# A change to a kernel

A Trainium2 kernel in raw Bass. Each change is traced through the code before it is run; then its result is given, and at the end why.

## The inputs

From the reference program:

~~~python
D_MODEL = 2048
BATCH = 1
SEQ = 512
DEPTH = 2
CHUNK = 64
HEAD_DIM = 64
D_MIX = D_MODEL
A_HEADS = (D_MIX // 2) // HEAD_DIM
A_WIDTH = A_HEADS * HEAD_DIM
A_LEFT_CHUNKS = 8
A_BAND = (A_LEFT_CHUNKS + 1) * CHUNK
MAX_REL_DIST = 128
B_HEADS = (D_MIX - A_WIDTH) // HEAD_DIM
B_WIDTH = B_HEADS * HEAD_DIM
B_KV_HEADS = max(1, B_HEADS // 8)
B_KV_WIDTH = B_KV_HEADS * HEAD_DIM
B_WINDOW = 128
B_BAND_CHUNKS = max(1, B_WINDOW // CHUNK)
B_BAND = B_BAND_CHUNKS * CHUNK
ROPE_THETA = 10000.0
EPS = 1e-6
NEG = -1e30
COL_SIZES = [A_WIDTH, A_WIDTH, A_WIDTH, A_WIDTH, B_WIDTH, B_KV_WIDTH, B_KV_WIDTH, B_WIDTH]
D_IN = sum(COL_SIZES)
SPLITS = [int(v) for v in np.cumsum(COL_SIZES)[:-1]]
kernel_name = "hybrid_chunked_relbias_swa_sink_gated"
_drawn_inputs = setup_inputs
def setup_inputs(seed: int = 0) -> dict:
    key = jax.random.key(seed)
    ks = jax.random.split(key, 8)
    x = jax.random.normal(ks[0], (BATCH, SEQ, D_MODEL), jnp.float32)
    norm_g = 1.0 + 0.02 * jax.random.normal(ks[1], (DEPTH, D_MODEL), jnp.float32)
    w_in = jax.random.normal(ks[2], (DEPTH, D_MODEL, D_IN), jnp.float32) * (D_MODEL ** -0.5)
    a_rel_bias = 0.1 * jax.random.normal(ks[3], (DEPTH, A_HEADS, 2 * MAX_REL_DIST + 1), jnp.float32)
    b_sinks = 0.5 * jax.random.normal(ks[4], (DEPTH, B_HEADS), jnp.float32)
    w_out = jax.random.normal(ks[5], (DEPTH, D_MIX, D_MODEL), jnp.float32) * (D_MIX ** -0.5)
    final_norm_g = 1.0 + 0.02 * jax.random.normal(ks[6], (D_MODEL,), jnp.float32)
    return {"x": x, "norm_g": norm_g, "w_in": w_in, "a_rel_bias": a_rel_bias,
            "b_sinks": b_sinks, "w_out": w_out, "final_norm_g": final_norm_g}
def setup_inputs(seed=0):
    import zlib
    import numpy as np
    out = dict(_drawn_inputs(seed))
    spreads = {}
    factors = {'norm_g': 8.0, 'a_rel_bias': 8.0, 'b_sinks': 8.0, 'final_norm_g': 2.79}
    for name, (base, spread) in spreads.items():
        noise = np.random.default_rng([zlib.crc32(name.encode()), seed]).standard_normal(out[name].shape)
        drawn = base * np.exp(spread * noise) if base else spread * noise
        out[name] = __import__('jax').numpy.asarray(drawn.astype(out[name].dtype))
    for name, factor in factors.items():
        out[name] = (out[name] * factor).astype(out[name].dtype)
    return out
~~~

## The kernel

This version passes the check below. Parts that the changes do not touch are left out, as marked.

~~~python
from contextlib import ExitStack
import numpy as np
import concourse.bass as bass
from concourse import mybir
F32 = mybir.dt.float32
F32R = mybir.dt.float32r
ALU = mybir.AluOpType
ACT = mybir.ActivationFunctionType
P = 128
SEQ = 512
D_MODEL = 2048
DEPTH = 2
# ... lines 13 to 25 left out
PAIRS = A_WIDTH // P
PTS = 4
KC = KT // PTS
A_SLOTS = 4 * PAIRS
IN_TILES = (4 * A_WIDTH + 2 * B_WIDTH + 2 * KV_WIDTH) // P
OUT_TILES = D_MODEL // P
TILES = IN_TILES + OUT_TILES
E_A = 8
UNITS_B = PAIRS // 2
E_B = 4
STEPS_B = UNITS_B * E_B
E_LAYER = PAIRS * E_A + STEPS_B
V_LAYER = PAIRS + 1
ROPES = PAIRS + 1
ROWS_IN, ROWS_OUT = PTS - 1, 3
ROWS_LAYER = ROWS_IN + ROWS_OUT
SUM_FIRST = 2
SUM_END = (OUT_TILES // 2, OUT_TILES // 2 - 1)
SUM_K = 5
CHUNKS = (("s", 0), ("s", 1), ("s", 2), ("s", 3), ("s", 4), ("p", 0), ("p", 1), ("p", 2))
BLOCKS = 7 * P
PLAIN = 4 * P
N_PLAIN = KT // 2 - SUM_K
SUM_PLACES = 3
SUM_TURNS = tuple(len(range(p, SUM_K, SUM_PLACES)) for p in range(SUM_PLACES))
# ... lines 51 to 66 stand in the diff
TILES_B = (("q", 2), ("q", 3), ("g", 0), ("q", 4), ("q", 5), ("g", 1), ("q", 6), ("q", 7),
           ("g", 2), ("g", 3), ("g", 4), ("g", 5), ("g", 6), ("g", 7))
POINTS_B = PTS * len(TILES_B)
Q_AT = (12, 24, 38)
GATED_AT = (16, 25, 37, 41, 45, 49, 55, 57)
N_SET = 4
WARM = 17
X_TILES = (1, 1, 2, 2, 2, 4, 4)
X_FIRST = tuple(sum(X_TILES[:c]) for c in range(len(X_TILES)))
EXT = 640
PT_STEP = 384
PT_A = 1664
Q_B = 2048
ARENA = SEQ * 2 + 2 * PT_A
N_CONST = 6
def trunk(nc, xT, w, rb, sinks, gains, cos, sin, eye, flip, ext, xs, ys, out):
    with ExitStack() as ctx:
        def sb(name, shape, dt=F32):
            return ctx.enter_context(nc.sbuf_tensor(name, shape, dt))
        def bank(name):
            return ctx.enter_context(nc.psum_tensor(name, [P, SEQ], F32))
        def sem(name):
            return ctx.enter_context(nc.semaphore(name))
# ... lines 90 to 105 left out
        temp = sb("temp", [P, 7, SEQ])
# ... lines 107 to 123 left out
        t_q, t_k, t_sw, t_ot, t_gate, t_graw, t_cos = (temp[:, i, :] for i in range(7))
# ... lines 125 to 127 left out
        acc = [t_graw, t_gate]
# ... lines 129 to 176 left out
        proj_done = sem("proj_done")
        rows_done = sem("rows_done")
        part_done = sem("part_done")
        proj_free = sem("proj_free")
# ... lines 181 to 193 left out
        k_done = sem("k_done")
# ... lines 195 to 242 left out
        def tile0(L):
            return L * TILES
# ... lines 245 to 248 left out
        def step_a(L, a):
            return L * E_LAYER + a * E_A
        def step_b(L, n):
            return L * E_LAYER + (n + PAIRS * E_A)
        def out_b(L, n):
            return L * (4 * PAIRS) + (n + 2 * PAIRS)
        def tile_b(T, kind, b):
            return T + (A_SLOTS + 4 + TILES_B.index((kind, b)))
        def queries_tile(T, b):
            return T + (A_SLOTS + 1 + b) if b < 2 else tile_b(T, "q", b)
# ... lines 259 to 268 left out
        def att_a(L, a):
            return pair_a(L, a), L * V_LAYER + a, step_a(L, a)
        def xy_tile(j):
            if isinstance(j, int):
# ... lines 273 to 295 left out
        LAST_O = tile0(LAST) + IN_TILES
# ... lines 297 to 334 left out
        def in_place(i):
            kind, n = IN_CHUNKS[i]
# ... lines 337 to 346 left out
        def in_passed(eng, L, u, j):
            half, i = divmod(j, 8)
            if i == 7:
                eng.wait_ge(proj_done, tile0(L) + (u * 4) + (2 * half + 3))
            else:
                eng.wait_ge(in_done, L * (IN_PAIRS * 7 + PTS - 1) + (u * 14 + (half * 7 + i + PTS - 14)))
# ... lines 353 to 369 left out
        def _(sp):
# ... lines 371 to 387 left out
            def load_residual(L, j, par):
                with sp.If(L < 1):
                    rows = xT[:, j, :] if isinstance(j, int) else xT[:, bass.ds(j, 1), :].rearrange("p o s -> p (o s)")
# ... lines 391 to 404 left out
            def load_place(l, o, i, lows):
                n = tile0(l) + IN_TILES + 2 * o
# ... lines 407 to 412 left out
            def load_out(l):
# ... lines 414 to 427 left out
                n = tile0(l) + IN_TILES + 2 * SUM_END[l]
# ... lines 429 to 437 left out
            def load_in(T, L, u, j):
# ... lines 439 to 441 left out
                kind, c = IN_CHUNKS[i]
# ... lines 443 to 476 left out
            with sp.Fori(0, DEPTH) as L:
                T = tile0(L)
# ... lines 479 to 499 left out
                for s in range(2):
                    sp.wait_ge(w_lo_done, (T + A_SLOTS) * PTS + (s - 1))
                    sp.dma_start(w_raw[:, s, :], w_v[bass.ds(T * P + (A_SLOTS + s) * P, P), :]).then_inc(w_in[s], 16)
                load_strips(L, PAIRS - 1)
                sp.wait_ge(proj_done, T + (A_SLOTS + 1))
# ... lines 505 to 507 left out
                for s in range(4):
                    prefetch(T + A_SLOTS, s)
                    if s > 0:
                        swap(L, s - 1, T + (A_SLOTS + s - 1), t_q if s == 2 else t_k)
                for s in range(len(TILES_B)):
                    prefetch(T + (A_SLOTS + 4), s)
# ... lines 514 to 538 left out
        def _(pe):
# ... lines 540 to 568 left out
            def scores_a(g, v, e0, e):
                h, i = divmod(e, QT)
                if e == 0:
                    pe.wait_ge(q_done, g + 1)
                    pe.wait_ge(k_done, v + 1)
                if e >= 1:
                    pe.wait_ge(biased, e0 + e)
                n = (i + 1) * P
                dst = ps_s[0][:, 0:n]
                qs = q_st[:, h, i * P:(i + 1) * P]
                if i == 0:
                    both = ps_s[0][:, 0:2 * P].rearrange("p (w c) -> p w c", w=2)
                    pe.matmul(both, qs, k_st[:, :, h, 0:P], start=True, stop=True).then_inc(s_done, 1)
                    return
                pe.matmul(dst, qs, k_hi2[:, h, 0:n], start=True, stop=False)
                pe.matmul(dst, qs, k_lo2[:, h, 0:n], start=False, stop=True).then_inc(s_done, 1)
            def turn_a(e0, e):
                i = e % QT
                pe.wait_ge(normed, e0 + (e + 1))
                if e >= 1:
                    pe.wait_ge(pt_done, e0 + e)
# ... lines 590 to 593 left out
            def values_a(g, v, e0, h):
# ... lines 595 to 598 left out
                pe.wait_ge(pt_done, e0 + (h + 1) * QT)
# ... lines 600 to 606 left out
            def scores_b(L, n):
# ... lines 608 to 610 left out
                if n == 0:
                    pe.wait_ge(k_done, L * V_LAYER + V_LAYER)
# ... lines 613 to 622 left out
                pe.wait_ge(pt_done, step_b(L, n) - 1)
                for j, c, keys in blocks(n):
                    for r in range(2):
                        c0 = j * 256 + r * P
                        mm = pe.transpose(ps_t[n % 2][:, c0:c0 + P], probs[:, n % 2, c0:c0 + P], eye_sb[:, :])
                mm.then_inc(turned, 1)
            def values_b(L, n):
                kv = n // E_B // 2
                if n == 0:
                    pe.wait_ge(v_done, L * V_LAYER + V_LAYER)
                else:
                    pe.wait_ge(o_sum, out_b(L, n) - 1)
                pe.wait_ge(pt_done, step_b(L, n) + 1)
                for j, c, keys in blocks(n):
                    v = v_own if c % 2 or c == 0 else v_shift
                    for part in range(2):
                        mm = pe.matmul(ps_o[n % 2][:, j * 256:(j + 1) * 256], v[:, kv, c // 2, :],
                                       pt_b[part][:, n % 2, j * 256:(j + 1) * 256], start=part == 0, stop=part == 1,
                                       skip_group_check=True)
                mm.then_inc(o_done, 1)
            def attend(att, p):
                g, v, e0 = att
                if p in PV_A:
# ... lines 646 to 653 stand in the diff
                for n in at_point(point, TURN_AT):
                    turn_b(L, n)
                for n in at_point(point, 0):
                    scores_b(L, n)
            def unit(T, att):
                for s in range(4):
                    wait_bank(T, s)
# ... lines 661 to 667 stand in the diff
                (c1, c2), (pa, pb) = in_banks(pair)
                (c11, c12), (c21, _) = left_right(c1), left_right(c2)
                (p1, p6), (p5, p7) = left_right(pa), left_right(pb)
                h_hi = [left_right(act_hi[:, 2 * n + r, :]) for r in range(2)]
                h_lo = [left_right(act_lo[:, 2 * n + r, :]) for r in range(2)]
                t_hi = [left_right(h_sum(0, 2 * n + r)) for r in range(2)]
                t_lo = [left_right(h_sum(1, 2 * n + r)) for r in range(2)]
                pe.wait_ge(h_sum_lo, (L * IN_SUM_K + n + 1) * 2)
                products = ((c11, W12, h_hi[1][0], h_lo[1][0]), (c12, S4, h_hi[1][1], h_lo[1][1]),
                            (c21, W22, t_hi[1][0], t_lo[1][0]), (p1, W11, h_hi[0][0], h_lo[0][0]),
                            (p5, S1, t_hi[0][0], t_lo[0][0]), (p6, S2, t_hi[1][1], t_lo[1][1]),
                            (p7, S3, t_hi[0][1], t_lo[0][1]))
                for dst, b, hi, lo in products:
                    first = n == 0 and b in (W11, S1)
                    last = n == IN_SUM_K - 1 and dst not in (c11, c12, c21)
                    wh = in_block(hi_f, i, b)
                    pe.matmul(dst, wh, hi, start=first, stop=False, skip_group_check=True)
                    pe.matmul(dst, wh, lo, start=False, stop=False, skip_group_check=True)
                    mm = pe.matmul(dst, in_block(lo_f, i, b), hi, start=False, stop=last, skip_group_check=True)
                mm.then_inc(in_done, 1)
            def plain_products_in(pair, i, j):
                (c1, c2), _ = in_banks(pair)
                first = in_place(i).start
                for r, dst in enumerate((c1[:, :], c2[:, :])):
                    for k in range(2):
                        row = 2 * IN_SUM_K + 2 * j + k
                        cols = slice(first + (2 * r + k) * P, first + (2 * r + k + 1) * P)
                        last = j == KT // 2 - IN_SUM_K - 1 and k == 1
                        pe.matmul(dst, hi_f[:, cols], act_hi[:, row, :], start=j == 0 and k == 0, stop=False, skip_group_check=True)
                        pe.matmul(dst, hi_f[:, cols], act_lo[:, row, :], start=False, stop=False, skip_group_check=True)
                        mm = pe.matmul(dst, lo_f[:, cols], act_hi[:, row, :], start=False, stop=last, skip_group_check=True)
                if last:
                    mm.then_inc(proj_done, 2)
                else:
                    mm.then_inc(in_done, 1)
# ... lines 703 to 716 stand in the diff
                        sum_products_in(L, p // 8, i, n)
                    else:
                        plain_products_in(p // 8, i, n)
            def phase_b(L, T):
                B = T + (A_SLOTS + 4)
                for s in range(len(TILES_B)):
                    wait_bank(B, s)
                    for pt in range(PTS):
                        point = s * PTS + pt
                        attend_b(L, point)
                        if point == 1:
                            turn_v(B)
                        project(B, s, pt, count=rows_done if POINTS_B - PTS <= point < POINTS_B - 1 else None)
            def mean_square(L):
                pe.wait_ge(presum, L * 2 + 2)
                for t in range(QT):
                    mm = pe.matmul(ps_s[0][:, t:t + 1], acc[1][:, t * P:(t + 1) * P], ones_sb[:, 0:1],
                                   start=t == 0, stop=t == QT - 1, skip_group_check=True)
                mm.then_inc(ms_done, 1)
            def mean_square_half(h):
                sources = ((acc[1], presum, LAST * 2 + 3), (sq[0], half_sq, h * 2 + 1), (sq[1], half_sq, h * 2 + 2))
                for n, (src, ready, count) in enumerate(sources):
# ... lines 739 to 799 left out
            def sum_pair(L, o):
                pe.wait_ge(x_ready, (L + 1) * KT + 2 * o - 2)
                for i, (kind, n) in enumerate(CHUNKS):
                    if kind == "s" and o == SUM_FIRST:
                        pe.wait_ge(y_sum_lo, (L * SUM_K + n + 1) * 2)
                    pe.wait_ge(w_lo_done, (tile0(L) + IN_TILES + 2 * o) * PTS + i + 1)
# ... lines 806 to 820 left out
            for L in range(DEPTH):
                T = tile0(L)
# ... lines 823 to 837 left out
                unit(T + A_SLOTS, att_a(L, PAIRS - 1))
# ... lines 839 to 866 left out
        def _(act):
            def copy(dst, src, scale=1.0):
                return nc.scalar.activation(dst, src, ACT.Copy, scale=scale)
            def split_w(T, s, c, freed=None):
# ... lines 871 to 874 left out
                elif c == 0 or freed is not None:
# ... lines 876 to 907 left out
            def hi_p(g, e0, e):
                if e == QT:
                    act.wait_ge(o_done, g * 2 + 1)
                act.wait_ge(turned, e0 + (e + 1))
# ... lines 912 to 918 left out
            def softmax_a(e0, e, other):
                n = (e % QT + 1) * P
                row = probs[:, e % 2, 0:n]
                act.wait_ge(biased, e0 + (e + 1))
                nc.scalar.activation(row, row, ACT.Exp, bias=nmax[:, e % 2, 0:1], scale=-1.0,
                                     accum_out=psum_e[:, e % 2, 0:1]).then_inc(exp_done, 1)
                other()
                act.wait_ge(rden_done, e0 + (e + 1))
                copy(row, row, scale=rden[:, e % 2, 0:1]).then_inc(normed, 1)
            def softmax_b(L, n, other):
# ... lines 929 to 932 left out
                other()
# ... lines 934 to 936 left out
                        b = j * 2 + r
                        row = probs[:, n % 2, b * P:b * P + keys]
                        nc.scalar.activation(row, row, ACT.Exp, bias=nmax[:, n % 2, b:b + 1], scale=-1.0,
                                             accum_out=psum_e[:, n % 2, b:b + 1])
                for r in range(2):
                    last = nc.scalar.activation(sink_e[:, n % 2, r::2], nmax[:, n % 2, r::2], ACT.Exp,
                                                bias=psink_now[:, r:r + 1])
                last.then_inc(exp_done, 1)
            def half_out(g, h):
                act.wait_ge(o_done, g * 2 + (h + 1))
                copy(t_ot[64 * h:64 * h + 64, :], ps_o[h][64 - 64 * h:128 - 64 * h, :]).then_inc(o_half, 1)
            def half_out_b(L, n):
                act.wait_ge(o_done, out_b(L, n) + 1)
                for h in range(2):
                    last = copy(t_halves(n, slice(64 * h, 64 * h + 64)), out_cols(n, slice(64 - 64 * h, P - 64 * h), h))
                last.then_inc(o_half, 1)
            def gate(tile, dst):
                act.wait_ge(proj_free, tile + 1)
                nc.scalar.activation(dst, t_graw, ACT.Tanh).then_inc(tanh_done, 1)
            def attend(att, p, other=lambda: None):
                g, v, e0 = att
                if p in TURN_A:
# ... lines 959 to 966 stand in the diff
                for n in at_point(point, VALUES_AT):
                    half_out_b(L, n)
                for n in at_point(point, TURN_AT):
                    hi_p_b(L, n)
                scores = at_point(point, 0)
                for n in scores:
                    softmax_b(L, n, other)
                if not scores:
                    other()
            def square(L, j, half, par):
                act.wait_ge(x_ready, L * KT + (j + 1))
                act.wait_ge(acc_done[par], L * (KT // 2 - par) + half)
                nc.scalar.activation(sq[par], xy_tile(j), ACT.Square).then_inc(sq_done, 1)
            def scale_h(L, half):
                if half == 0:
                    act.wait_ge(h_lo_done, L * KT + KT)
                    if L > 0:
                        act.wait_ge(x_stored, 16 * OUT_TILES)
                for k in range(IN_SUM_K * half, IN_SUM_K * half + IN_SUM_K):
                    nc.scalar.activation(xy[:, k, :], xy[:, k, :], ACT.Copy,
                                         scale=gain_sb[:, L * KT + k:L * KT + k + 1]).then_inc(h_scaled, 1)
            def hi_h_sums(L, n):
# ... lines 989 to 998 left out
            def hi_place(l, o, i):
# ... lines 1000 to 1004 left out
                if i == 2 or i < 2 and o == SUM_FIRST:
                    act.wait_ge(proj_done, tile0(l) + IN_TILES + 2 * o + (i == 2))
                elif i < 2:
                    act.wait_ge(multiplied, nth(l, o - 1) * 7 + (4, 5)[i])
                elif i in (3, 4, 7):
                    act.wait_ge(multiplied, nth(l, o) * 7 + {3: 1, 4: 2, 7: 3}[i])
                copy(hi_f[:, place(i)], raw_f[:, place(i)]).then_inc(w_hi_done, 1)
            def out_sums(l):
# ... lines 1013 to 1025 left out
                        hi_place(l, o + 1, 0)
                    act.wait_ge(x_ready, (l + 1) * KT + 2 * o)
                    act.wait_ge(multiplied, nth(l, o) * 7 + 5)
                    copy(w1[:, 0:SEQ // 2], sum_banks(o)[1][0][:, 0:SEQ // 2]).then_inc(p1_copied, 1)
                    if o + 1 < SUM_END[l]:
                        hi_place(l, o + 1, 1)
                n = tile0(l) + IN_TILES + 2 * SUM_END[l]
                act.wait_ge(w_in[0], n * 8 + 16)
                for c in range(PTS):
                    copy(w_hi[:, 0, chunk(c)], w_raw[:, 0, chunk(c)]).then_inc(w_hi_done, 1)
            def hi_in(T, L, u, j):
                i = j % 8
                kind, n = IN_CHUNKS[i]
                if kind == "s":
                    act.wait_ge(in_wsum, (pair_in(L, u, j) * IN_SUM_K + (n + 1)) * 4)
                else:
                    act.wait_ge(in_raw[IN_PLACE[i]], raw_count(L, u, j))
                in_passed(act, L, u, j - 4)
                copy(hi_f[:, in_place(i)], raw_f[:, in_place(i)]).then_inc(w_hi_done, 1)
            def hi_next(T, L, c):
                if c == 0:
                    act.wait_ge(w_in[0], T * 8 + 16)
                in_passed(act, L, PAIRS - 1, 12 + c)
# ... lines 1049 to 1073 stand in the diff
                for s in range(4):
# ... lines 1075 to 1083 stand in the diff
                if kind == "a_first":
                    if p == 12:
                        hi_q(lambda: act.wait_ge(proj_free, T + 1), g)
# ... lines 1087 to 1093 stand in the diff
            def phase_b(L, T, points, split):
                for point in points:
                    if point == 0:
                        hi_q_b(L, 1, t_k)
                    attend_b(L, point, lambda: split(point))
                    if point == 1:
                        hi_v_b(L * V_LAYER + PAIRS)
                    if point in Q_AT:
                        for i in range(2):
                            hi_q_b(L, Q_AT.index(point) * 2 + 2 + i, t_queries(i))
                    if point and point % PTS == 0:
                        kind, b = TILES_B[point // PTS - 1]
                        if kind == "g":
                            gate(tile_b(T, "g", b), t_gate)
            def load_table(column):
                copy(scrap[:, column:column + 1], eps_sb[:, :])
            def root(L):
                act.wait_ge(ms_done, L + 1)
                nc.scalar.activation(r_cols[:, :], ps_s[0][:, 0:QT], ACT.Sqrt, scale=1.0 / D_MODEL,
                                     bias=eps_sb[:, 0:1]).then_inc(sqrt_done, 1)
            def split_first(n, c, whole):
                act.wait_ge(w_first[n][c], whole if c == PTS - 1 else 16)
                copy(w_hi[:, n % 2, chunk(c)], w_raw[:, n % 2, chunk(c)]).then_inc(w_hi_done, 1)
# ... lines 1117 to 1127 left out
            for L in range(DEPTH):
                T = tile0(L)
                load_table(1)
                for c in range(PTS):
# ... lines 1132 to 1135 left out
                    elif L > 0:
                        act.wait_ge(proj_done, T + 1)
                    for k in range(c * KC, (c + 1) * KC):
                        if L < 1:
                            if k in X_FIRST:
                                act.wait_ge(x_in[X_FIRST.index(k)], 16)
                                act.sem_inc(x_ready, X_TILES[X_FIRST.index(k)])
# ... lines 1143 to 1168 left out
                for s in (2, 3):
                    for pt in range(PTS):
# ... lines 1171 to 1175 left out
                        elif pt > 0:
                            hi_in(T, L, 1, pt - 1)
                        if p in (8, 9):
                            scale_h(L, p - 8)
                        if p in (10, 11, 14, 15):
                            hi_h_sums(L, (10, 11, 14, 15).index(p))
# ... lines 1182 to 1185 left out
                unit(T + A_SLOTS, L, att_a(L, PAIRS - 1), ("b", None))
# ... lines 1187 to 1202 left out
                def weights(point):
                    split_w(T + (A_SLOTS + 4), point // PTS + 1, point % PTS)
# ... lines 1205 to 1260 left out
        def _(dve):
# ... lines 1262 to 1274 left out
            def lo_q(g):
                dve.wait_ge(q_hi_done, g + 1)
                for h in range(2):
                    own, other = slice(64 * h, 64 * h + 64), slice(64 - 64 * h, 128 - 64 * h)
                    dst = q_st[other, h, :].rearrange("p (t c) -> p t c", t=QT)
# ... lines 1280 to 1283 left out
            def lo_q_b(L, b, t):
                dve.wait_ge(q_hi_done, pair_b(L, b) + 1)
                for h in range(2):
                    own, other = slice(64 * h, 64 * h + 64), slice(64 - 64 * h, 128 - 64 * h)
                    last = low(q_b[other, b % 2, :, h, :], t[own, :].rearrange("p (n c) -> p n c", c=CHUNK),
                               q_b[own, b % 2, :, h, :].bitcast(F32), SCALE)
                last.then_inc(q_done, 1)
            def lo_k(v):
# ... lines 1292 to 1296 left out
                last.then_inc(k_done, 1)
# ... lines 1298 to 1310 left out
            def bias_a(v, i0, e0, e):
                v2 = i0 * 2
                n = (e % QT + 1) * P
                if e == 0:
                    dve.wait_ge(strips_in, i0 * 32 + 32)
                dve.wait_ge(s_done, e0 + (e + 1))
                carry_wait(dve)
                bias = strips[:, e // QT, SEQ - n:SEQ]
                if e % QT == 0:
                    low_part = probs[:, e % 2, P:2 * P]
                    nc.vector.tensor_tensor(low_part, ps_s[0][:, P:2 * P], bias, ALU.add).then_inc(low_biased, 1)
                    dve.wait_ge(low_biased, v2 + (e // QT + 1))
                    carry_wait(dve)
                    bias = low_part
                nc.vector.tensor_tensor_reduce(
                    out=probs[:, e % 2, 0:n], in0=ps_s[0][:, 0:n], in1=bias,
                    scale=-1.0, scalar=LOWEST, op0=ALU.add, op1=ALU.min,
                    accum_out=nmax[:, e % 2, 0:1]).then_inc(biased, 1)
# ... lines 1329 to 1341 left out
            def invert(e0, e):
                dve.wait_ge(exp_done, e0 + (e + 1))
                nc.vector.reciprocal(rden[:, e % 2, 0:1], psum_e[:, e % 2, 0:1]).then_inc(rden_done, 1)
# ... lines 1345 to 1358 left out
            def lo_p(e0, e):
                dve.wait_ge(pt_hi_done, e0 + (e + 1))
# ... lines 1361 to 1380 left out
            def sum_halves(g, h, tile, k):
                dve.wait_ge(o_half, g * 2 + (h + 1))
                rows, other = slice(64 * h, 64 * h + 64), slice(64 - 64 * h, 128 - 64 * h)
                nc.vector.tensor_tensor(xy_rows(rows, tile), ps_o[h][rows, :], t_ot[rows, :], ALU.add).then_inc(o_join, 1)
                y = xy_rows(rows, tile)[:, SEQ - P:SEQ]
                parts = [ps_o[1 - h][half, w * P:(w + 1) * P] for half in (rows, other) for w in range(2)]
                for n, part in enumerate(parts):
                    dve.wait_ge(o_join, (k + h) * 4 + (n + 1))
                    nc.vector.tensor_tensor(y, part, y, ALU.add).then_inc(o_join if n < 3 else o_sum, 1)
            def xy_rows(rows, j):
                if isinstance(j, int):
                    return xy[rows, j, :]
                return xy[rows, bass.ds(j, 1), :].rearrange("p o s -> p (o s)")
            def gated(g, tile):
                dve.wait_ge(o_sum, g * 2 + 2)
                dve.wait_ge(gate_done, g + 1)
                nc.vector.tensor_tensor(xy_tile(tile), xy_tile(tile), t_gate, ALU.mult).then_inc(y_done, 1)
            def gated_b(L, b):
                dve.wait_ge(o_sum, out_b(L, b // 2 * E_B + E_B))
                dve.wait_ge(gate_done, pair_b(L, b) + 1)
                nc.vector.tensor_tensor(xy_tile(PAIRS + b), xy_tile(PAIRS + b), t_gate, ALU.mult).then_inc(y_done, 1)
            def gate(g):
                dve.wait_ge(tanh_done, g + 1)
                nc.vector.scalar_tensor_tensor(out=t_gate, in0=t_gate, scalar=1.0, in1=t_graw, op0=ALU.add,
                                               op1=ALU.mult).then_inc(gate_done, 1)
            def take_sinks(L, D):
                col = L * PAIRS + 2 * D
                nc.vector.tensor_copy(nsink_now[:, :], nsink[:, bass.ds(col, 2)]).then_inc(sink_copied, 1)
                nc.vector.tensor_copy(psink_now[:, :], psink[:, bass.ds(col, 2)]).then_inc(sink_copied, 1)
# ... lines 1410 to 1417 stand in the diff
                    h = PV_A.index(p)
                    sum_halves(g, h, tile, (L * PAIRS + ab) * 2)
# ... lines 1420 to 1427 stand in the diff
                for n in at_point(point, VALUES_AT):
                    sum_halves_b(L, n)
                for n in at_point(point, TURN_AT):
                    lo_p_b(L, n)
                for n in at_point(point, 0):
                    bias_b(L, n)
            def duties(T, L, p, nxt):
                kind, g, v = nxt
                if kind == "a_first":
                    if p == 12:
                        dve.wait_ge(ext_out, 16)
                        take(T, 0, t_q, ps=ps_t[0])
                        take(T, 1, t_k, ps=ps_o[1])
                        take(T, 2, t_graw, 0.5, ps=ps_o[0])
                    if p == 13:
                        lo_q(g)
                    if p == 14:
                        lo_k(v)
                if kind == "b":
                    if p == 4:
# ... lines 1448 to 1456 stand in the diff
            def lo_in(T, j):
                dve.wait_ge(w_hi_done, T * PTS + (j + 1))
                i = j % 8
                low(lo_f[:, in_place(i)], raw_f[:, in_place(i)], hi_f[:, in_place(i)].bitcast(F32)).then_inc(w_lo_done, 1)
            def lo_next(T, c):
                dve.wait_ge(w_hi_done, T * PTS + (c + 1))
                low(w_lo[:, 0, chunk(c)], w_raw[:, 0, chunk(c)], w_hi[:, 0, chunk(c)].bitcast(F32)).then_inc(w_lo_done, 1)
            def sum_of_products_in(L, u, p):
                q = pair_in(L, u, p)
                done = q * 4 + 4
                (p1, p6), (p5, p7) = (left_right(b) for b in in_banks(p // 8)[1])
                (w1l, w1r), (w2l, w2r) = left_right(in_w1), left_right(in_w2)
                dve.wait_ge(in_copied, q + 1)
                nc.vector.tensor_tensor(w2r, p6, w1l, ALU.add).then_inc(in_summed, 1)
                dve.wait_ge(in_summed, done + 1)
                nc.vector.tensor_tensor(w2l, p7, w2r, ALU.add).then_inc(in_summed, 1)
                nc.vector.tensor_tensor(w1r, p5, w2r, ALU.add).then_inc(in_summed, 1)
                dve.wait_ge(in_summed, done + 3)
                nc.vector.tensor_tensor(w2r, p5, w2l, ALU.add).then_inc(in_summed, 1)
            def take_pair(T, L, u, pair, dsts):
                q = pair_in(L, u, pair * 8)
                dve.wait_ge(proj_done, T + (2 * pair + 3))
                dve.wait_ge(in_summed, q * 4 + 8)
                rows = list(zip(in_banks(pair)[0], (in_w1, in_w2), dsts))
                for bank_of, row, (dst, scale) in rows:
                    nc.vector.tensor_tensor(dst, bank_of[:, :], row, ALU.add).then_inc(rows_added, 1)
                for n, (bank_of, row, (dst, scale)) in enumerate(rows):
                    dve.wait_ge(rows_added, q * 2 + (2 * L + n + 3))
                    nc.vector.scalar_tensor_tensor(out=dst, in0=dst, scalar=scale, in1=rstd[:, :], op0=ALU.mult, op1=ALU.mult
                                                   ).then_inc(proj_free, 1)
# ... lines 1487 to 1511 stand in the diff
                for j in (2 * n, 2 * n + 1):
# ... lines 1513 to 1526 stand in the diff
                B = T + (A_SLOTS + 4)
                for point in points:
                    if point == 0:
                        dve.wait_ge(q_done, pair_b(L, 1))
                        take(B, -1, t_v)
                        lo_q_b(L, 1, t_k)
                    elif point % PTS == 0 and point <= POINTS_B:
                        s = point // PTS - 1
                        kind, b = TILES_B[s]
                        if kind == "g":
                            take(B, s, t_graw, 0.5)
                        else:
                            take(B, s, t_queries(b))
                    attend_b(L, point)
                    split(point)
                    if point == 1:
                        lo_v_b(L * V_LAYER + PAIRS)
                    for i in range(2):
                        if point - i in Q_AT:
                            lo_q_b(L, Q_AT.index(point - i) * 2 + 2 + i, t_queries(i))
                    if point % PTS == 1 and 1 < point <= POINTS_B + 1:
                        kind, b = TILES_B[point // PTS - 1]
                        if kind == "g":
                            gate(pair_b(L, b))
                    if point in GATED_AT:
                        gated_b(L, GATED_AT.index(point))
# ... lines 1553 to 1585 left out
            def lo_place(l, o, i):
                dve.wait_ge(w_hi_done, (tile0(l) + IN_TILES + 2 * o) * PTS + i + 1)
# ... lines 1588 to 1602 left out
            def add_products(l, o):
                dve.wait_ge(proj_done, tile0(l) + IN_TILES + 2 * o + 3)
# ... lines 1605 to 1609 left out
            def out_sums(l):
                O = tile0(l) + IN_TILES
# ... lines 1612 to 1666 left out
            def sum_odd(L, j, half, src=sq[1], count=None):
                dve.wait_ge(sq_done, L * KT + (j + 1) if count is None else count)
                if isinstance(half, int) and half == 0:
# ... lines 1670 to 1685 left out
            for L in range(DEPTH):
                T = tile0(L)
# ... lines 1688 to 1702 left out
                dve.wait_ge(w_lo_second, L * PTS + PTS)
                dve.sem_inc(w_lo_done, PTS)
                if L < 1:
                    dve.wait_ge(rb_in, 16)
                    far = bass.AP(tensor=ext_sb.tensor, offset=ext_sb.offset + (EXT - REL),
                                  ap=[list(ext_sb.ap[0]), [0, EXT - REL]])
                    nc.vector.tensor_copy(ext_sb[:, 0:EXT - REL], far).then_inc(ext_made, 1)
                for pt in range(PTS - 1):
                    split_w(T, 2, pt)
                if L < 1:
                    sums_even_first((0, 2))
                split_w(T, 2, PTS - 1)
                if L < 1:
                    sums_even_first(range(4, KT, 2))
                for s in (2, 3):
                    for pt in range(PTS):
                        p = s * PTS + pt
                        if p == 2 * PTS + 2:
                            presum_squares(L)
                        if p == 3 * PTS - 1:
                            invert_root(L)
                        if p == 3 * PTS:
                            take_rstd(L)
# ... lines 1726 to 1733 stand in the diff
                dve.wait_ge(proj_free, T + 4)
                dve.sem_inc(rows_added, 2)
                dve.wait_ge(k_done, L * V_LAYER + 1)
                carry_wait(dve)
                if L < 1:
                    dve.wait_ge(const_in, 16 * N_CONST)
                    nc.vector.tensor_scalar(nsink[:, :], psink[:, :], -1.0, None, ALU.mult).then_inc(nsink_set, 1)
                    dve.wait_ge(nsink_set, 1)
                if L > 0:
                    nc.vector.memset(strips[64:P, :, SEQ - CHUNK:SEQ], NEG).then_inc(strips_set, 1)
                    dve.wait_ge(strips_set, 1)
                    dve.wait_ge(x_stored, 16 * OUT_TILES)
                    carry_wait(dve)
                with dve.Fori(1, PAIRS - 1) as u:
                    unit_sums(T + u * 4, L, u, att_a(L, u - 1), u - 1, pair_a(L, u), L * V_LAYER + u)
                u = PAIRS - 1
                unit_sums(T + u * 4, L, u, att_a(L, u - 1), u - 1, pair_a(L, u), L * V_LAYER + u)
                unit(T + A_SLOTS, L, att_a(L, PAIRS - 1), PAIRS - 1, ("b", None, None))
                O = T + IN_TILES
                def lo_ys(first, last):
                    for k in range(first, last):
                        dve.wait_ge(y_hi_done, L * KT + (k + 1))
                        low(act_lo[:, k, :], xy[:, k, :], act_hi[:, k, :].bitcast(F32)).then_inc(y_lo_done, 1)
                def weights(point):
                    split_w(T + (A_SLOTS + 4), point // PTS + 1, point % PTS)
# ... lines 1759 to 1838 left out
        def _(pool):
            def sum_even(L, j, half, src=sq[0], count=None):
                pool.wait_ge(sq_done, L * KT + (j + 1) if count is None else count)
                if isinstance(half, int) and half == 0:
# ... lines 1843 to 1869 left out
            def sum_w_in(L, u, j):
                i = j % 8
                n = IN_CHUNKS[i][1]
# ... lines 1873 to 1884 left out
            with pool.Fori(0, DEPTH) as L:
                for n in range(IN_SUM_K):
                    sum_h(L, n)
                with pool.Fori(1, PAIRS) as u:
                    for j in range(16):
                        if IN_CHUNKS[j % 8][0] == "s":
                            sum_w_in(L, u, j)
                B = tile0(L) + A_SLOTS
# ... lines 1893 to 1897 left out
                for b in range(2, PAIRS):
                    rope(queries_tile(tile0(L), b), t_queries(b), L, b + 1)
# ... lines 1900 to 1922 left out
def kernel(**inputs):
# ... lines 1924 to 1927 left out
    for layer in range(DEPTH):
# ... lines 1929 to 1936 left out
        for n in range(4, A_SLOTS, 2):
# ... lines 1938 to 1963 left out
~~~

## The check

Each version is built for the chip and then run in the instruction-level simulator with its race detector on. The run must end, and the outputs must be finite and agree with the reference within bounds. A version can fail by a data race, a semaphore race, a deadlock, NaN or inf, wrong values, a read of memory that it has not written, or a refusal by the build. The simulator fills memory that was never written with NaN and refuses most reads of bytes that still belong to an earlier tile.

## Change 1, to the kernel above

~~~diff
--- before.py
+++ after.py
@@ -51,16 +51,20 @@
 PLAIN_FIRST = (SUM_PLACES * BLOCKS, SUM_PLACES * BLOCKS + PLAIN, SUM_PLACES * BLOCKS - PLAIN)
 W11, W12, S3, W22, S1, S2, S4 = range(7)
 IN_SUM_K = 4
-IN_CHUNKS = (("p", 0), ("s", 0), ("s", 1), ("s", 2), ("s", 3), ("p", 1), ("p", 2), ("p", 3))
+IN_CHUNKS = (("p", 0), ("p", 1), ("s", 0), ("s", 1), ("s", 2), ("s", 3), ("p", 2), ("p", 3))
 IN_PAIRS = 2 * (PAIRS - 1)
 IN_PLACE = (0, 1, 2, 3, 4, 1, 2, 3)
 IN_FIRST = (0, PLAIN, PLAIN + BLOCKS, PLAIN + 2 * BLOCKS, PLAIN + 3 * BLOCKS)
 IN_TURNS = (1, 2, 2, 2, 1)
-AHEAD = 3
+HI_AHEAD = 3
+LO_AHEAD = 2
 Y_STAGE = 6
 SUM_AT = 6
-PV_A = (6, 11)
-TURN_A = tuple(range(2, 2 + E_A))
+SCORES_A = (0, 1, 3, 4, 6, 7, 9, 10)
+TURN_A = tuple(p + 2 for p in SCORES_A)
+PV_A = (7, 13)
+TANH_AT, TURN_V_AT, GATE_AT = 3, 4, 5
+HI_Q_AT, LO_Q_AT, HI_K_AT, LO_K_AT = 10, 11, 11, 12
 SCORES_B = (2, 5, 8, 11, 15, 18, 21, 24, 28, 31, 34, 37, 41, 44, 47, 50)
 TURN_AT = 3
 VALUES_AT = 5
@@ -646,8 +650,8 @@
                     values_a(g, v, e0, PV_A.index(p))
                 if p in TURN_A:
                     turn_a(e0, TURN_A.index(p))
-                if p < E_A:
-                    scores_a(g, v, e0, p)
+                if p in SCORES_A:
+                    scores_a(g, v, e0, SCORES_A.index(p))
             def attend_b(L, point):
                 for n in at_point(point, VALUES_AT):
                     values_b(L, n)
@@ -661,7 +665,7 @@
                     for pt in range(PTS):
                         p = s * PTS + pt
                         attend(att, p)
-                        if p == 1:
+                        if p == TURN_V_AT:
                             turn_v(T)
                         project(T, s, pt)
             def sum_products_in(L, pair, i, n):
@@ -703,14 +707,14 @@
             def unit_sums(T, L, u, att):
                 for p in range(16):
                     attend(att, p)
-                    if p == 1:
+                    if p == TURN_V_AT:
                         turn_v(T)
                     i = p % 8
                     kind, n = IN_CHUNKS[i]
                     q = pair_in(L, u, p)
                     if i == 0:
                         pe.wait_ge(in_summed, q * 4 + 4)
-                    if i == 1:
+                    if i == 2:
                         pe.wait_ge(rows_added, q * 2 + (2 * L + 2))
                     pe.wait_ge(w_lo_done, T * PTS + (p + 1))
                     if kind == "s":
@@ -959,8 +963,8 @@
                     hi_p(g, e0, TURN_A.index(p))
                 if p in PV_A:
                     half_out(g, PV_A.index(p))
-                if p < E_A:
-                    softmax_a(e0, p, other)
+                if p in SCORES_A:
+                    softmax_a(e0, SCORES_A.index(p), other)
                 else:
                     other()
             def attend_b(L, point, other=lambda: None):
@@ -1049,25 +1053,26 @@
                 copy(w_hi[:, 0, chunk(c)], w_raw[:, 0, chunk(c)]).then_inc(w_hi_done, 1)
             def copy_p1(L, u, p):
                 q = pair_in(L, u, p)
-                in_passed(act, L, u, p // 8 * 8 + 4)
+                in_passed(act, L, u, p // 8 * 8 + 5)
                 act.wait_ge(rows_added, q * 2 + (2 * L + 2))
                 copy(in_w1[:, 0:SEQ // 2], in_banks(p // 8)[1][0][:, 0:SEQ // 2]).then_inc(in_copied, 1)
             def unit_sums(T, L, u, att, g):
                 for p in range(16):
                     def other():
-                        if isinstance(u, int) and p + AHEAD >= 16:
-                            hi_next(tile0(L) + A_SLOTS, L, p + AHEAD - 16)
+                        if isinstance(u, int) and p + HI_AHEAD >= 16:
+                            hi_next(tile0(L) + A_SLOTS, L, p + HI_AHEAD - 16)
                         else:
-                            hi_in(T, L, u, p + AHEAD)
+                            hi_in(T, L, u, p + HI_AHEAD)
                     attend(att, p, other)
-                    if p == 1:
+                    if p == TANH_AT:
+                        gate(T - 2, t_gate)
+                    if p == TURN_V_AT:
                         hi_v_a(att[1])
-                        gate(T - 2, t_gate)
                     if p % 8 == SUM_AT:
                         copy_p1(L, u, p)
-                    if p == 9:
+                    if p == HI_Q_AT:
                         hi_q(lambda: act.wait_ge(proj_free, T + 1), g)
-                    if p == 12:
+                    if p == HI_K_AT:
                         hi_k(lambda: act.wait_ge(proj_free, T + 2))
             def unit(T, L, att, nxt):
                 hi_next(T, L, PTS - 1)
@@ -1075,9 +1080,10 @@
                     for pt in range(PTS):
                         p = s * PTS + pt
                         attend(att, p, lambda: split_w(T, s + 1, pt))
-                        if p == 1:
+                        if p == TANH_AT:
+                            gate(T - 2, t_gate)
+                        if p == TURN_V_AT:
                             hi_v_a(att[1])
-                            gate(T - 2, t_gate)
                         duties(T, L, p, nxt)
             def duties(T, L, p, nxt):
                 kind, g = nxt
@@ -1087,7 +1093,7 @@
                     if p == 13:
                         hi_k(lambda: act.wait_ge(proj_free, T + 2))
                 if kind == "b":
-                    if p == 8:
+                    if p == HI_K_AT:
                         hi_k(lambda: act.wait_ge(rope_done, L * ROPES + 1))
                     if p == 12:
                         hi_q_b(L, 0, t_q)
@@ -1410,8 +1416,8 @@
                 dve.wait_ge(sink_copied, col + 2)
             def attend(att, p, L, ab, tile, other=lambda: None):
                 g, v, e0 = att
-                if p < E_A:
-                    bias_a(v, L * PAIRS + ab, e0, p)
+                if p in SCORES_A:
+                    bias_a(v, L * PAIRS + ab, e0, SCORES_A.index(p))
                 if p in TURN_A:
                     lo_p(e0, TURN_A.index(p))
                 if p in PV_A:
@@ -1420,8 +1426,8 @@
                     if h == 1:
                         gated(g, tile)
                 other()
-                if p < E_A:
-                    invert(e0, p)
+                if p in SCORES_A:
+                    invert(e0, SCORES_A.index(p))
             def attend_b(L, point):
                 for n in at_point(point, 1):
                     normalise_b(L, n)
@@ -1448,9 +1454,10 @@
                         take(T, 0, t_k)
                     if p == 8:
                         take(T, 1, t_q)
-                    if p == 9:
+                    if p == LO_K_AT:
                         lo_k(L * V_LAYER + PAIRS)
                     if p == 12:
+                        dve.wait_ge(k_done, L * V_LAYER + V_LAYER)
                         take(T, 2, t_k)
                     if p == 13:
                         lo_q_b(L, 0, t_q)
@@ -1487,25 +1494,25 @@
             def unit_sums(T, L, u, att, ab, g, v):
                 for p in range(16):
                     def other():
-                        if isinstance(u, int) and p + AHEAD >= 16:
-                            lo_next(tile0(L) + A_SLOTS, p + AHEAD - 16)
+                        if isinstance(u, int) and p + LO_AHEAD >= 16:
+                            lo_next(tile0(L) + A_SLOTS, p + LO_AHEAD - 16)
                         else:
-                            lo_in(T, p + AHEAD)
+                            lo_in(T, p + LO_AHEAD)
                     if p == PV_A[0]:
                         dve.wait_ge(y_kept, L * (16 * (PAIRS - 2)) + u * 16)
                         carry_wait(dve)
                     attend(att, p, L, ab, Y_STAGE, other)
-                    if p == 1:
+                    if p == TURN_V_AT:
                         lo_v_a(att[1])
-                    if p == 2:
+                    if p == GATE_AT:
                         gate(att[0])
                     if p % 8 == SUM_AT:
                         sum_of_products_in(L, u, p)
                     if p == 8:
                         take_pair(T, L, u, 0, ((t_q, 1.0), (t_k, 1.0)))
-                    if p == 9:
+                    if p == LO_Q_AT:
                         lo_q(g)
-                    if p == 13:
+                    if p == LO_K_AT:
                         lo_k(v)
                 take_pair(T, L, u, 1, ((t_graw, 0.5), (t_v, 1.0)))
             def lo_h_sums(L, n):
@@ -1513,14 +1520,15 @@
                     dve.wait_ge(h_sum_hi, L * (2 * IN_SUM_K) + (j + 1))
                     low(h_sum(1, j), xy[:, j, :], h_sum(0, j).bitcast(F32)).then_inc(h_sum_lo, 1)
             def unit(T, L, att, ab, nxt):
-                lo_next(T, PTS - 1)
+                for c in range(LO_AHEAD, PTS):
+                    lo_next(T, c)
                 for s in range(4):
                     for pt in range(PTS):
                         p = s * PTS + pt
                         attend(att, p, L, ab, ab, lambda: split_w(T, s + 1, pt))
-                        if p == 1:
+                        if p == TURN_V_AT:
                             lo_v_a(att[1])
-                        if p == 2:
+                        if p == GATE_AT:
                             gate(att[0])
                         duties(T, L, p, nxt)
             def phase_b(L, T, points, split):
@@ -1726,8 +1734,8 @@
                         duties(T, L, p, ("a_first", pair_a(L, 0), L * V_LAYER))
                         if s == 2:
                             split_w(T, 3, pt)
-                        elif pt > 0:
-                            lo_in(T + 4, pt - 1)
+                        elif pt > PTS - 1 - LO_AHEAD:
+                            lo_in(T + 4, pt - (PTS - LO_AHEAD))
                         if p in (10, 11, 14, 15):
                             lo_h_sums(L, (10, 11, 14, 15).index(p))
                 take(T, 3, t_v, ps=ps_t[1])
~~~

### Trace

1. Hunks in order.
   - Constants: IN_CHUNKS is reordered (two plain chunks lead). AHEAD splits into HI_AHEAD 3 and LO_AHEAD 2. Scores move to 0,1,3,4,6,7,9,10, turns to 2,3,5,6,8,9,11,12, values from (6,11) to (7,13). V turn, gate and q/k splits get named points.
   - PE: `attend`, `turn_v` at 4, `rows_added` wait moved to i == 2.
   - ACT: softmax points; `copy_p1` waits on chunk 5; gate at 3, hi_v at 4, hi_q at 10, hi_k at 11, in the "b" duties too.
   - DVE: bias and invert points; lo_k at 12 plus a `k_done` wait before `take(T, 2, t_k)`; lo_in two ahead; lo_next for c 2 and 3 in `unit`; preload of two chunks.

2. Do the new chunks fit their places? IN_PLACE is (0,1,2,3,4,1,2,3); places 1 to 4 are BLOCKS = 896 columns at 512, 1408, 2304, 3200, ending at 4096. The sum chunks now fall at i = 2..5, places 2, 3, 4, 1, all 896 wide. Place 0 still holds the plain i = 0. They fit. The SP's loads and `raw_count` are left out.

3. PE accumulation. i = 0 starts c1 and c2; i = 1 adds with start false; the sum chunk n = 0 starts only pa and pb, through W11 and S1. `last` for pa and pb falls at n = 3, now i = 5, and `copy_p1` waits on `p // 8 * 8 + 5` at p = 6 and 14. Plain j = 3 is still i = 7 and increments `proj_done` by 2; the other seven increment `in_done`, so the counts keep their meaning. `rows_added` at i == 2 precedes the first write of pa and pb. i = 1 writes only c1 and c2, as i = 0 does after the `in_summed` wait. The body of `in_banks` is left out, but p1 adds no bank to those p0 already wrote.

4. Lookahead. Before the loop, pt = 2 and 3 give lo_in 0 and 1; p = 0 gives 2, p = 13 gives 15, p = 14 and 15 give the next unit's 0 and 1, or lo_next 0 and 1 in the last unit. `unit` then does 2 and 3. No index is skipped or repeated. PE chunk p needs DVE iteration p-2, that needs ACT iteration p-3, and that waits on chunk p-4. This closes without a cycle. `hi_next` c waits on chunk 12+c: columns 512..1023 belong to j = 13, 1024..1535 to j = 13 and 14, so chunks 13 and 14 cover them.

5. Attention ring. Turn e waits `normed` e+1: turn 2 at p = 5, softmax 2 at p = 3. Scores k come after turn k-2: for k = 2, 2 ≤ 3; for k = 4, 5 ≤ 6; for k = 7, 9 ≤ 10, so the two `probs` slots are free. Values 0 at p = 7 waits `pt_done` e0+4, from lo_p 3 at DVE p = 6. Values 1 at p = 13 waits e0+8, from lo_p 7 at p = 12. hi_p 4 at p = 8 waits `o_done` g*2+1, given at p = 7. No deadlock in these lines.

6. q_st and k_st. The last scores are at p = 10. ACT's softmax 7 waits `biased`, which waits `s_done`; hi_q (after attend 10) and hi_k (11) follow that. In "b", hi_k moved from 8 to 11 for the same reason, and lo_k at 12 is followed by `dve.wait_ge(k_done, L * V_LAYER + V_LAYER)`, exactly lo_k(L*V_LAYER+PAIRS)'s count, before t_k is rewritten. Closed.

7. Does `turn_v` at p = 4 land on a bank in use? Its body is left out. `values_b` for n == 0 waits `v_done` where later n wait `o_sum`, which fits a ps_o bank. ps_o is idle from the previous unit's p = 13 sums until p = 7. Turns also have a gap at 4. Nothing printed shows a conflict. Gate at ACT 3 and DVE 5 precedes gated at 13.

8. What else was timed against the old second values at p = 11? In the last A unit, ACT's "b" duties keep `if p == 12: hi_q_b(L, 0, t_q)`, and DVE keeps `lo_q_b(L, 0, t_q)` at 13. These write q_b. Where is q_b? `ARENA = SEQ * 2 + 2 * PT_A` = 1024 + 3328 = 4352 columns, and `Q_B = 2048`. The A phase fits there as q_st (2 × 512 = 1024) and two pt parts of 1664. For the B phase, pt_b's two parts, two slots of 512 each, come to 2048, and q_b from 2048 takes 2 × 8 × 2 × 64 = 2048, ending at 4096. The constants read as one arena shared by both phases; the allocation lines themselves are left out.

9. Overlap of b = 0, columns 2048..3071. If q_st lies first, pt parts are 1024..2687 and 2688..4351: both are hit. If pt lies first, the parts are 0..1663 and 1664..3327: the second is hit. Either way q_b lies over live P-transposed data.

10. Order before: PE read pt for h = 1 at p = 11, and ACT's `half_out` at 11 waited `o_done` g*2+2 ahead of hi_q_b at 12. That wait guarded the arena. Now `half_out(g, 1)` runs at p = 13. At p = 12 ACT does hi_p 7, then `other`, then hi_q_b, while DVE's lo_p 7 is writing pt and PE's `values_a` at 13 has not read it. hi_k at 11 and rope give no order against values h = 1, which itself waits for `pt_done`, not for q_hi. So ACT's write and PE's read are unordered, unless the omitted body of hi_q_b has its own `o_done` wait, which the old order made unnecessary.

11. DVE's lo_q_b at 13: attend 13 contains sum_halves(1), which waits `o_half` and hence the values, so that half is ordered. This leaves the ACT write exposed.

12. SP's y store and strip loads now wait on later events (gated at 13, bias 7 at 10). The printed `load_strips(L, PAIRS - 1)` comes after the last unit's weight loads, so it forms no cycle; the rest is left out.

13. Weighing: chunk order, lookahead, counts and k_st are handled. The unmoved hi_q_b at p = 12, against values now at 13, is the fault met first: an unordered write of q_b over pt that PE still has to read, which the race detector should report ahead of any wrong values. The forecast rests on the arena reading of ARENA and Q_B, so some chance of a pass remains.

Verdict before the run: it fails with a data race (chance of passing: 30 in 100).

### Result

The version passed the check. It also gave the right result on a Trainium2 chip.

## Why change 1 passed

A near version failed with a data race:

~~~text
RaceCondition: Single-core race (core 0)
WRITE(temp) without proper synchronization with prior op READ(temp) which is DVE instruction #732, but this WRITE is only synchronized with DVE instructions through #727.
Prior Instruction I-10833 : DVE TensorTensor out=[dt.float32r@k_st_set+132096:[[2048, 64], [1, 512]]] in=[dt.float32@temp_set+512:[[3584, 64], [1, 512]], dt.float32@k_st_set:[[2048, 64], [1, 512]]] op=AluOpType.subtract 
[cut]
~~~

From that version to this one:

~~~diff
--- before.py
+++ after.py
@@ -1458,4 +1458,5 @@
                         lo_k(L * V_LAYER + PAIRS)
                     if p == 12:
+                        dve.wait_ge(k_done, L * V_LAYER + V_LAYER)
                         take(T, 2, t_k)
                     if p == 13:
~~~

The near version broke in the "b" duties. `lo_k` for the last K moves from p == 9 to `LO_K_AT = 12`, and at the same point `take(T, 2, t_k)` rewrites `t_k`, which `lo_k` reads. The new line between them, `dve.wait_ge(k_done, L * V_LAYER + V_LAYER)`, holds the write back. `lo_k` is called with v = L * V_LAYER + PAIRS, and since V_LAYER = PAIRS + 1 the waited count is v + 1, the one its `last.then_inc(k_done, 1)` brings.

The near version lacks only this line. Its message names a DVE subtract that reads `temp_set+512`, which is `t_k` (index 1 of `temp`), and writes `k_st_set`: that is `lo_k`. The unsynchronized WRITE is likely the `take`, since the message is cut before naming it.

With the write read as this `take` on DVE, the message gives the rule: DVE program order was not accepted as ordering it after DVE instruction #732, because the known synchronization reached only #727.

In the kernel before the change `lo_k` stood at p = 9, three points before the `take`. `sum_halves` at p = 11 waited on `o_join`, which DVE itself raises after `lo_k`, so the write was likely already covered there. Whether the near version goes wrong on a chip is not run.

The trace in hindsight. Steps 8 to 10 went wrong. They took `ARENA = SEQ * 2 + 2 * PT_A` and `Q_B = 2048` to mean that `q_b` lies over live `pt` data, and that `hi_q_b(L, 0, t_q)` at p = 12 has no guard against the values at 13. Neither the allocation nor the body of `hi_q_b` is printed. Step 9's "Either way" covers only two guessed layouts, and step 10's conclusion that the write is now unordered rests on that overlap and on the unprinted body. Step 10 is right that ACT's `half_out` at p = 11 came before `hi_q_b` in the old order. The last sentence of step 11 and the forecast in step 13 repeat the unsupported conclusion. Printed helpers do carry their own guards, as `hi_p` does with `act.wait_ge(o_done, g * 2 + 1)`. The run with the race detector reported no such conflict; which unseen line or layout rules it out is not shown.

Step 6 found the decisive line and its count, but called it closed in one clause. It did not say that both instructions are on DVE, nor that the waits inside the old distance of three points had likely been the protection. The other recounted numbers, in steps 2 to 5, hold.

To carry over. When a schedule change moves the last reader of a temporary next to the instruction that rewrites it on the same Vector queue, check for a wait on the reader's completion count between them. A suspected overlap built only from size constants, without the printed allocation, should not carry the verdict.
